# A change to a kernel

A Trainium2 kernel in raw Bass. Each change is traced through the code before it is run; then its result is given, and at the end why.

## The inputs

From the reference program:

~~~python
D_MODEL = 1024
BATCH = 1
SEQ = 512
DEPTH = 2
F_WIDTH = D_MODEL
F_GROUP_DIM = 128
F_GROUPS = F_WIDTH // F_GROUP_DIM
RET_HEADS = 4
RET_DK = D_MODEL // RET_HEADS
RET_DV = D_MODEL // RET_HEADS
RET_QK = RET_HEADS * RET_DK
RET_V = RET_HEADS * RET_DV
CHUNK = 128
ROPE_BASE = 10000.0
DECAY_OFFSET_FWD = 0.0
DECAY_OFFSET_BWD = 0.5
D_FF = 2816
CONV_WIDTH = 3
N_MOD = 6
EPS = 1e-6
IN_SIZES = (F_WIDTH, RET_QK, RET_QK, RET_V, RET_V, D_MODEL, D_MODEL)
D_IN = F_WIDTH + 2 * RET_QK + 2 * RET_V + 2 * D_MODEL
DEPTH_2 = 1
CTX_LEN = 256
GRID_W = 64
N_MOD_2 = 9
M_HEADS = 4
M_HD = 128
M_W = M_HEADS * M_HD
CONV_W = 3
POOL_WINDOWS = (2, 4, 8, 16)
POOL_GROUPS = len(POOL_WINDOWS)
POOL_W = 512
POOL_GW = POOL_W // POOL_GROUPS
MIX_W = M_W + POOL_W
M_COLS = 3 * M_W + 4 * M_HEADS
IN_COLS = M_COLS + POOL_W
_drawn_inputs = setup_inputs
def setup_inputs(seed=0):
    out = dict(first_inputs(seed))
    for name, value in second_inputs(seed + 1).items():
        if name != "x":
            out[name + "_2"] = value
    return out
def setup_inputs(seed=0):
    import zlib
    import numpy as np
    out = dict(_drawn_inputs(seed))
    spreads = {}
    factors = {'norm1_g': 6.387,
     'norm2_g': 5.009,
     'conv_b': 5.343,
     'conv_b_2': 3.691,
     'i_bias_2': 8.0,
     'head_norm_2': 4.978}
    for name, (base, spread) in spreads.items():
        noise = np.random.default_rng([zlib.crc32(name.encode()), seed]).standard_normal(out[name].shape)
        drawn = base * np.exp(spread * noise) if base else spread * noise
        out[name] = __import__('jax').numpy.asarray(drawn.astype(out[name].dtype))
    for name, factor in factors.items():
        out[name] = (out[name] * factor).astype(out[name].dtype)
    return out
~~~

## The kernel

This version passes the check below. Parts that the changes do not touch are left out, as marked.

~~~python
from contextlib import ExitStack
import numpy as np
import concourse.bass as bass
from concourse import mybir
F32 = mybir.dt.float32
F32R = mybir.dt.float32r
ALU = mybir.AluOpType
ACT = mybir.ActivationFunctionType
S = 512
C = 256
D = 1024
DT = 8
FF = 2816
NH = 4
EPS = 1e-6
GATE_ROWS = 36
NS = 4
NW = 3
AHEAD = 2
# ... lines 20 to 37 left out
        self.upto = {}
class Signal:
    def __init__(self, name, sem, plan, step=1):
        self.name, self.sem, self.step, self.n = name, sem, step, 0
# ... lines 42 to 44 left out
    def up(self, *names):
        self.n += self.step
        for name in names:
            self.value[name] = self.n
        return self.step
# ... lines 50 to 55 left out
    def wait_ge(self, signal, *name):
        value = signal.at(name)
        if self.passed.get(signal.name, 0) < value:
            self.passed[signal.name] = value
            self.e.wait_ge(signal.sem, value)
# ... lines 61 to 70 left out
    def hand(self, i, signal, *freed):
        self.freed[i] = (signal, freed)
    def take(self, lane, name, signal, *freed):
        i = self.n % self.size
        self.n += 1
        self.wait(lane, i)
        before = self.freed[i]
        self.freed[i] = (signal, freed)
        self.place[name] = i, before and (before[0].name, before[1])
        return i
# ... lines 81 to 92 left out
        self.n, self.d, self.done = 16, 0, {("ada", 0, 0), ("ada", 0, 1)}
# ... lines 94 to 115 left out
        for _ in range(2 if self.d == 0 else 1):
            self.half_step()
    def need(self, *job):
        while job not in self.done:
            self.step()
    def tick(self):
        if self.whole and self.n < len(MODS) and self.vectors(self.n) == 1:
            self.step()
        else:
            self.half_step()
        self.beside()
# ... lines 127 to 137 left out
def program(nc, ws, wm, xT, cT, params, cond, consts, max_rows, out, plan):
    dry, chunks, upto = plan.dry, plan.chunks, plan.upto
    signals = {}
    ctx = ExitStack()
    with ctx:
# ... lines 143 to 145 left out
        def sb(name, shape, dt=F32, stack=None):
            return (stack or ctx).enter_context(nc.sbuf_tensor(name, shape, dt))
        mm = signal("mm")
        whi, hi, ev, sq = (signal(n) for n in ("whi", "hi", "ev", "sq"))
        wlo, lo, dv, ssq, modv = (signal(n) for n in ("wlo", "lo", "dv", "ssq", "modv"))
        plo, pssq, power, padd, pw = (signal(n) for n in ("plo", "pssq", "pow", "padd", "pw"))
# ... lines 152 to 158 left out
        stage = sb("stage", [128, NS, 1024])
        WH = sb("WH", [128, NW, 1024], F32R)
        WL = sb("WL", [128, NW, 1024], F32R)
        HH = sb("HH", [128, DT, S], F32R)
        HL = sb("HL", [128, DT, S], F32R)
        GH = sb("GH", [128, NSLOT, S], F32R)
        GL = sb("GL", [128, NSLOT, S], F32R)
        GHf = GH[:, :, :].rearrange("p a b -> p (a b)")
        GLf = GL[:, :, :].rearrange("p a b -> p (a b)")
        X = sb("X", [128, DT, S])
        Z = sb("Z", [128, DT, S])
        SCR = sb("SCR", [128, 7, S])
        SSQ = sb("SSQ", [128, S])
        PAR = sb("PAR", [128, NP])
        MOD = sb("MOD", [128, 2, 48])
        MOD2 = sb("MOD2", [128, 72, 2])
        AB = sb("AB", [128, 8])
        V4 = sb("V4", [128, 8])
        HM = sb("HM", [128, 4])
        OC = sb("OC", [128, 3])
        IDN = sb("IDN", [128, 128])
# ... lines 180 to 182 left out
        RC = sb("RC", [128, 8])
# ... lines 184 to 188 left out
        CB = sb("CB", [128, 2, 1024], stack=st1)
# ... lines 190 to 194 left out
        GC = sb("GC", [128, 10, GATE_ROWS])
# ... lines 196 to 203 left out
        PS = [ctx.enter_context(nc.psum_tensor(f"ps{i}", [128, S], F32)) for i in range(8)]
        STAT, DEN = PS[6], PS[7]
        banks = Ring("banks", 6, plan)
        sa = Ring("sa", 4, plan)
        sd = Ring("sd", 3, plan)
        sn = Ring("sn", 2, plan)
        def SA(*name):
            return SCR[:, sa.of(*name), :]
        def SD(*name):
            return SCR[:, 4 + sd.of(*name), :]
        def SN(*name):
            return SCR[:, 5 + sn.of(*name), :]
        def bank(*name):
            return PS[banks.of(*name)]
        def par(name, i, n=1):
            return PAR[:, PCOLS[name] + i:PCOLS[name] + i + n]
        def slot(i, n=S):
            return GH[:, i, 0:n], GL[:, i, 0:n]
        def hx(k, n=S):
            return HH[:, k, 0:n], HL[:, k, 0:n]
# ... lines 224 to 230 left out
        def xx(t):
# ... lines 232 to 261 left out
            return T[:, 12, :].rearrange("p (t c g) -> p t c g", c=16, g=8)[:, :, :, g]
        def middle_from(p):
            return transform(p, 64, 65).to_broadcast([128, 4, 16])
        def transform(p, a, b):
            return p[:, 0:264].rearrange("p (t c) -> p t c", c=66)[:, :, a:b]
        MIDDLE = GHf[:, 13 * S:15 * S]
        HELD = tuple(T[:, 2:4, :].rearrange("p a b -> p (a b)") for T in (HH, HL))
# ... lines 269 to 280 stand in the diff
        def split_done(i):
            if chunks[i][0][0] == "poolm" and chunks[i][0][2] == 0:
                return whi, "w", i
            return wlo, "w", i
        def reciprocal(g):
            return (SCR[:, 5, :], SCR[:, 6, :], SSQ[:, :], TAB[:, 1280:1792])[g]
        WOB = [0, 1, 4, 5, 2, 3, 0, 1]
# ... lines 288 to 323 left out
        def tensor(e):
            pe = Lane(e)
            cur = {"n": -1, "used": 8}
            def block(*specs):
                if cur["used"] + len(specs) > 8:
                    cur["n"] += 1
                    cur["used"] = 0
                    if dry:
                        chunks.append([])
                if dry:
                    chunks[cur["n"]].extend(specs)
                if cur["used"] == 0:
                    pe.wait_ge(*split_done(cur["n"]))
# ... lines 337 to 343 stand in the diff
                e.matmul(o, wh, mh, start=start, stop=False, **more)
                e.matmul(o, wh, ml, start=False, stop=False, **more)
                return e.matmul(o, wl, mh, start=False, stop=stop, **more)
            def ended(inst, *names):
                inst.then_inc(mm.sem, mm.up(*names, ("w", cur["n"])))
                for name in names:
                    upto[name] = cur["n"]
            def done(inst, *names):
                inst.then_inc(mm.sem, mm.up(*names))
                for name in names:
                    upto[name] = cur["n"]
            def take_bank(name, freed_by, *freed):
                return PS[banks.take(pe, name, freed_by, *freed)]
            def lin(name, nk, spec, mov, o, ready=None, bg=True, lows=lo):
                for k in range(nk):
                    if ready:
                        pe.wait_ge(lows, *ready(k))
                    wh, wl = block(spec(k))
                    inst = mm3(o, wh, wl, *mov(k), k == 0, k == nk - 1)
                    if k == nk - 1:
                        ended(inst, name)
                    elif cur["used"] == 8:
                        ended(inst)
                if bg:
                    walk.tick()
            def lin2(names, specs, mov, outs, norm):
                close()
                for k in range(8):
                    mh, ml = mov(k)
                    blocks = [block(*[spec(k) for spec in specs])]
                    pairs = [(blocks[0][0][:, a:a + 128], blocks[0][1][:, a:a + 128]) for a in (0, 128)]
                    pe.wait_ge(hi, "h", norm, k)
# ... lines 376 to 386 left out
            def several(names, spec, mov, tiles, norm):
                close()
                for k in range(8):
                    mh, ml = mov(k)
                    parts = []
                    for i in range(len(names)):
                        wh, wl = block(spec(i, k))
                        parts.append((wh, wl, cur["n"], cur["used"] == 8))
                    upto[(norm, k)] = cur["n"]
                    pe.wait_ge(hi, "h", norm, k)
# ... lines 397 to 410 left out
            stat = {"free": None, "sums": None}
            def stat_free():
                if stat["free"]:
                    s, name = stat["free"]
                    pe.wait_ge(s, *name)
            def warm(n):
                pe.wait_ge(dv, "ones")
                i = banks.n % 6
                banks.wait(pe, i)
                for _ in range(n):
                    e.matmul(PS[i][:, :], ONR[:, 0:1].to_broadcast([128, 128]), ONR[:, 0:1].to_broadcast([128, S]), start=True, stop=True)
# ... lines 422 to 439 left out
            def spread(col, t):
                return e.matmul(STAT[:, t * 128:t * 128 + 128], col.to_broadcast([128, 128]), IDN[:, :], start=True, stop=True)
# ... lines 442 to 603 left out
            def conv_ffn(l):
# ... lines 605 to 615 left out
                def up(c):
                    p = take_bank(("up", l, c), dv, "up", l, c)
                    lin(("up", l, c), 8, lambda k: ("ffn_up", l, k * 128, c * 128), hx, p[:, :])
                for half in range(2):
                    for jj in range(11):
                        j0 = half * 11 + jj
# ... lines 622 to 643 left out
            def ada_norm(j, col, n, alone=0):
                k = ("an", j, col)
                walk.need("mod", 0, 3 * j)
                walk.need("mod", 0, 3 * j + 1)
                yield
                if k not in TILE_SUMS:
                    warm(alone)
                    rms_first(k, n, 0, 7)
                warm(alone)
                yield
                rms_last(k, n, dv, "aff", k, 7)
                warm(alone)
                yield
                for _ in range(DT):
                    yield
# ... lines 659 to 670 left out
            def out_alone(j, more):
# ... lines 672 to 674 left out
                def x_of(t):
                    p = take_bank(("xs", k, t), ev, "out+", k, t)
                    pe.wait_ge(*((dv, "out+", ("ao", 0, 0), t) if j == 1 else (ev, "out+", ("ao", 1, 0), t)))
                    e.matmul(p[:, :], IDN[:, :], X[:, t, :], start=True, stop=False)
                def plus(t):
                    pe.wait_ge(dv, "out", k, t)
                    done(e.matmul(bank("xs", k, t)[:, :], IDN[:, :], SD("out", k, t), start=False, stop=True), ("xs", k, t))
                def tile_sum(t):
                    a = ("an",) + more
                    pe.wait_ge(*((ssq, "pair", a, t) if t < 6 else (sq, "sq", a, t)))
                    for c in range(4):
                        at = slice(c * 128, c * 128 + 128)
                        inst = e.matmul(DEN[:, c:c + 1], SA("sq", a, t)[:, at] if t else SSQ[:, at], OC[:, 0:1],
                                        start=t == 0 and c == 0, stop=t == 7, skip_group_check=True)
                    done(inst, ("sum", a, t), *([("ss", a)] if t == 7 else []))
# ... lines 690 to 699 left out
                if more:
                    for t in (2, 6, 4, 7):
                        if t == 6:
                            warm(3)
                        tile_sum(t)
            def closing_norm():
# ... lines 706 to 709 left out
                rms_last(k, S, dv, "fin", 7)
                yield
                for _ in range(DT):
                    yield
                yield from ada_norm(0, 0, S)
            def swiglu(who, f, half, n, mov, ready):
# ... lines 716 to 721 stand in the diff
                        lin2([("sa", who, half, jj), ("sb", who, half, jj)],
                             [lambda k, c=c: ("ffn_w_in", f, k * 128, c * 128) for c in (j0, 22 + j0)], mov,
                             [p0[:, 0:n], p1[:, 0:n]], ready)
                    else:
                        lin(("sa", who, half, jj), 8, lambda k: ("ffn_w_in", f, k * 128, j0 * 128), mov, p0[:, 0:n])
                        p1 = take_bank(("sb", who, half, jj), dv, "sb", who, half, jj)
                        lin(("sb", who, half, jj), 8, lambda k: ("ffn_w_in", f, k * 128, (22 + j0) * 128), mov, p1[:, 0:n])
                if (who, half) == ("c", 1):
                    walk.pace = (1, 1)
                for nn in range(8):
                    p = take_bank(("sd", who, half, nn), dv if half else ev, "sd", who, half, nn)
                    lin(("sd", who, half, nn), 11, lambda k: ("ffn_w_out", f, (half * 11 + k) * 128, nn * 128),
# ... lines 734 to 765 left out
            for k in range(8):
                wh, wl = block(*[("w_in2", 0, k * 128, 512 + q * 128) for q in range(4)])
# ... lines 768 to 787 left out
            for h in range(NH):
                px = take_bank(("ux", h), dv, "ux", h)
                pc = take_bank(("uc", h), dv, "uc", h)
                for k in range(8):
                    wh, wl = block(("w_in2", 0, k * 128, h * 128))
# ... lines 793 to 800 left out
            for k in range(8):
                wh, wl = block(*[("w_in2", 0, k * 128, 512 + q * 128) for q in range(4)])
# ... lines 803 to 810 left out
            def columns_of_gates():
# ... lines 812 to 814 left out
                for c in range(10):
                    src = T3[:, c * 128:c * 128 + 128] if c < 6 else T1[:, (c - 4) * 128:(c - 3) * 128]
# ... lines 817 to 826 left out
            for k in range(8):
                wh, wl = block(*[("w_in2", 0, k * 128, 1552 + q * 128) for q in range(4)])
# ... lines 829 to 908 left out
            def pool_mean(g):
# ... lines 910 to 912 left out
                for t in range(4):
                    ph, _ = block(*[("poolm", g, t * 128, q * 128) for q in range(4)])
# ... lines 915 to 942 left out
            def early(*units):
                for nn, k in units:
# ... lines 945 to 953 left out
                    wh, wl = block(("w_out2", 0, k * 128, nn * 128))
# ... lines 955 to 1010 left out
            normalize(NH - 1, 0)
            early((2, 0), (2, 1), (2, 2))
            normalize(NH - 1, 1)
            early((2, 4), (2, 5), (2, 6), (2, 7))
            head_sums(NH - 1)
            early(*[(3, k) for k in (0, 1, 2, 4, 5, 6, 7)])
# ... lines 1017 to 1034 stand in the diff
            act = Lane(e)
            at = {"w": 0}
            def weights(name=None, ahead=AHEAD):
                want = -1 if name is None else upto.get(name, -1)
                while at["w"] <= min(want + ahead, len(chunks) - 1):
                    i = at["w"]
                    src, wh, _ = low_stage(i)
                    if split_done(i)[0] is wlo and chunks[i][0][0] == "poolm":
# ... lines 1043 to 1049 stand in the diff
                        e.activation(wh[:, 0:512], SD("wsum", *of), ACT.Copy)
                        e.activation(wh[:, 512:1024], src[:, 512:1024], ACT.Copy).then_inc(whi.sem, whi.up(("w", i)))
                    else:
                        act.wait_ge(landed[i % NS], "w", i)
                        if chunks[i][0][0] == "w_middle" and chunks[i][0][1]:
                            act.wait_ge(mm, "yr", 0, 7)
                        elif chunks[i][0][0] == "w_q" and chunks[i][0][1] == 0:
                            act.wait_ge(mm, "og", 3)
                        e.activation(wh, src, ACT.Copy).then_inc(whi.sem, whi.up(("w", i)))
# ... lines 1059 to 1063 left out
            def mod_work(m, d):
                which, l, v, d = MODS[m]
                if which == "cond":
                    b, w = mod_buffer(m)
                    act.wait_ge(modl[b], "m", m)
                    act.wait_ge(modv, "ada", 1, 5)
                    e.activation(CB[:, d, :], w, ACT.Silu).then_inc(ev.sem, ev.up(("cond", d)))
            walk = Walk(load=mod_load, work=mod_work)
            def high(dst, src, *name, **more):
                e.activation(dst, src, ACT.Identity if "bias" in more else ACT.Copy, **more).then_inc(hi.sem, hi.up(name))
            def take(name, freed_by, *freed):
                return SCR[:, sa.take(act, name, freed_by, *freed), :]
            def square(k, t, src, n, first=False):
                if first:
                    if k in FIRST_SQUARE:
                        act.wait_ge(mm, "ss", FIRST_SQUARE[k])
                    e.activation(SSQ[:, 0:n], src, ACT.Square).then_inc(sq.sem, sq.up(("sq", k, t)))
                else:
                    T = take(("sq", k, t), *((mm, "ss", k) if k in IN_TURN and t == (1 if k[0] == "r" else 7) else added_by(k, t)))
                    e.activation(T[:, 0:n], src, ACT.Square).then_inc(sq.sem, sq.up(("sq", k, t)))
# ... lines 1084 to 1086 left out
            def affine_one(k, t, n, dst, bias):
                act.wait_ge(dv, "aff", k, t)
# ... lines 1089 to 1298 left out
            def ada_norm(j, col, n, dst):
                walk.need("mod", 0, 3 * j)
                walk.need("mod", 0, 3 * j + 1)
                yield
                yield
                yield
                for t in range(DT):
                    affine_one(("an", j, col), t, n, dst, lambda t: MOD2[:, 24 * j + t, col:col + 1])
                    yield
# ... lines 1308 to 1321 left out
            def out_alone(j, more):
                k = ("ao", j, 0)
                walk.need("mod", 0, 3 * j + 2)
                def bring(t):
                    act.wait_ge(mm, "xs", k, t)
                    e.activation(X[:, t, :], bank("xs", k, t)[:, :], ACT.Copy).then_inc(ev.sem, ev.up(("out+", k, t)))
                for t in range(DT) if more else ():
                    if t in (1, 3, 5):
                        act.wait_ge(mm, "xs", k, t)
                        square(("an",) + more, t, bank("xs", k, t)[:, :], S)
                        if t < 5:
                            bring(t)
                    else:
                        act.wait_ge(*out_added(k, t))
                        square(("an",) + more, t, X[:, t, :], S, first=t == 0)
                for t in (5,) if more else (1, 3, 5):
                    bring(t)
# ... lines 1339 to 1361 left out
                    e.activation(T, bank("sa", who, half, jj)[:, 0:n], ACT.Silu).then_inc(ev.sem, ev.up(("sa", who, half, jj)))
# ... lines 1363 to 1495 left out
            def exponents(h, c, d):
                a, b = spans(c, d)
                _, rest = diagonal(c, d, b - a)
                if rest.stop > rest.start:
# ... lines 1500 to 1502 left out
                    e.activation(weights_of(h, c, d)[:, rest], maximum(h, d)[:, a:b][:, rest], ACT.Exp, scale=-1.0,
                                 bias=GC[:, c, 32 * d + h:32 * d + h + 1]).then_inc(ev.sem, ev.up(("e", h, c, d)))
            def masked_exponents(h, c, d):
                a, b = spans(c, d)
                dd, _ = diagonal(c, d, b - a)
# ... lines 1508 to 1621 left out
                denominators(h)
                sums_out(h, 0)
                sums_out(h, 1)
            weights(("early", 1, 7), ahead=2)
            weights(("early", 2, 7))
            head_squares(NH - 1)
# ... lines 1628 to 1635 stand in the diff
                act.wait_ge(dv, "hn2", NH - 1)
# ... lines 1637 to 1646 stand in the diff
        def vector(e):
            dve = Lane(e)
            at = {"w": 0}
            def weights(name=None, ahead=AHEAD):
                want = -1 if name is None else upto.get(name, -1)
                while at["w"] <= min(want + ahead, len(chunks) - 1):
                    i = at["w"]
                    src, wh, wl = low_stage(i)
                    of = folded_weights(i)
                    if chunks[i][0][0] == "poolm":
                        if split_done(i)[0] is wlo:
                            dve.wait_ge(landed[i % NS], "w", i)
                            dve.wait_ge(mm, "w", i - NW)
                            e.tensor_copy(wh, src).then_inc(wlo.sem, wlo.up(("w", i)))
                    elif of:
# ... lines 1662 to 1664 left out
                        e.tensor_tensor(wl[:, 512:1024], src[:, 512:1024], wh[:, 512:1024].bitcast(F32), ALU.subtract).then_inc(
                            wlo.sem, wlo.up(("w", i)))
                    elif chunks[i][0][0] == "w_middle":
                        part = slice(64, 128)
                        dve.wait_ge(whi, "w", i)
                        e.tensor_tensor(wl[part, :], src[part, :], wh[part, :].bitcast(F32), ALU.subtract).then_inc(
                            wlo.sem, wlo.up(("w", i)))
                    else:
                        dve.wait_ge(whi, "w", i)
                        e.tensor_tensor(wl, src, wh.bitcast(F32), ALU.subtract).then_inc(wlo.sem, wlo.up(("w", i)))
                    at["w"] += 1
            def mod_work(m, d):
# ... lines 1677 to 1680 left out
                if which == "ada":
                    dve.wait_ge(ev, "silu")
                    bias, res = par("adab", l * 48 + v * 8 + t), MOD[:, l, v * 8 + t:v * 8 + t + 1]
                else:
                    dve.wait_ge(ev, "cond", d)
                    bias, res = par("bmod", v * 16 + 2 * t + d), MOD2[:, v * 8 + t, d:d + 1]
                dve.wait_ge(modl[b], "m", m)
                parts = [(w, CB[:, d, :], w)]
                if d:
                    dve.wait_ge(modv, "m", m, 0, 1)
                if d < walk.vectors(m) - 1:
                    parts = [(w[:, a:a + 512], CB[:, d, a:a + 512], PS[7][:, :]) for a in (0, 512)]
                    if MODS[m - 1][0] == "mod":
                        dve.wait_ge(modv, "m", m - 1, 0, 1)
                for i, (a, b, products) in enumerate(parts):
                    if i:
                        dve.wait_ge(modv, "m", m, d, 0)
                    e.tensor_tensor_reduce(out=products, in0=a, in1=b, scale=1.0, scalar=res if i else bias, op0=ALU.mult,
                                           op1=ALU.add, accum_out=res).then_inc(
                                               modv.sem, modv.up(("m", m), ("m", m, d, i), (which, l, v)))
            walk = Walk(work=mod_work)
            def made(inst, *name):
                inst.then_inc(dv.sem, dv.up(name))
            def take(name, freed_by, *freed):
                return SCR[:, 4 + sd.take(dve, name, freed_by, *freed), :]
# ... lines 1706 to 1708 left out
            def low_of(dst, src, high_part, scalar, op, *name):
                dve.wait_ge(hi, *name)
                e.scalar_tensor_tensor(out=dst, in0=src, scalar=scalar, in1=high_part.bitcast(F32), op0=op,
                                       op1=ALU.subtract).then_inc(lo.sem, lo.up(name))
# ... lines 1713 to 1717 left out
                e.tensor_tensor(SSQ[:, 0:n], SSQ[:, 0:n], SA("sq", k, t)[:, 0:n], ALU.add).then_inc(
                    ssq.sem, ssq.up(("sum", k, t)))
            def pair_of_squares(k, t, n):
                A = SA("sq", k, t) if t else SSQ
                dve.wait_ge(sq, "sq", k, t + 1)
                e.tensor_tensor(A[:, 0:n], A[:, 0:n], SA("sq", k, t + 1)[:, 0:n], ALU.add).then_inc(
                    ssq.sem, ssq.up(("pair", k, t)))
# ... lines 1725 to 1730 left out
                made(e.tensor_scalar(V4[:, 0:nt], sums[:, 0:nt], EPS, None, ALU.add), "eps", k)
# ... lines 1732 to 1753 left out
            def scale_of(k, mod, gain):
                made(e.scalar_tensor_tensor(out=AB[:, :], in0=mod, scalar=1.0, in1=gain, op0=ALU.add, op1=ALU.mult), "ab", k)
            def token_mix(l):
# ... lines 1757 to 1849 left out
                for n in range(8):
# ... lines 1851 to 1853 left out
                    A, B = bank("ya", l, n), SA("yb", l, n)
# ... lines 1855 to 1960 left out
            def conv_ffn(l):
# ... lines 1962 to 1973 left out
                for half in range(2):
                    for jj in range(11):
# ... lines 1976 to 1990 left out
                        A, B = SA("up", l, j0), SA("up", l, 22 + j0)
# ... lines 1992 to 2017 left out
            def ada_norm(j, col, n, src, dst):
                k = ("an", j, col)
                walk.need("mod", 0, 3 * j)
                walk.need("mod", 0, 3 * j + 1)
                dve.wait_ge(modv, "mod", 0, 3 * j + 1)
                scale_of(k, MOD2[:, 24 * j + 8:24 * j + 16, col], par("npre", j * 8, 8))
                last_square(k, n)
                yield
                rms_first(k, n)
                yield
                yield
                dve.wait_ge(dv, "ab", k)
                if k != ("an", 0, 1):
                    dve.wait_ge(*x_written(k))
                if k == ("an", 2, 0):
                    dve.wait_ge(ev, "out+", ("ao", 1, 0), 5)
                yield from affine_steps(k, n, src, dst, lambda t: AB[:, t:t + 1], lambda t: MOD2[:, 24 * j + t, col:col + 1])
# ... lines 2035 to 2111 left out
                    made(e.tensor_tensor(T, bank("sb", who, half, jj)[:, 0:n], T, ALU.mult), "sb", who, half, jj)
# ... lines 2113 to 2277 left out
            def both_directions(h):
                A = SN("dn", h, 0)
# ... lines 2280 to 2288 left out
            def head_norm(h):
                A = SN("dn", h, 0)
# ... lines 2291 to 2378 left out
            weights(("early", 1, 7), ahead=2)
            for d in range(2):
                normalize(NH - 1, d)
            both_directions(NH - 1)
            weights(("early", 2, 7))
            rms_first(("hn", NH - 1), S)
            head_norm(NH - 1)
# ... lines 2386 to 2400 stand in the diff
        def gpsimd(e):
            pool = Lane(e)
            def root(k, n):
                nt = n // 128
                pool.wait_ge(dv, "eps", k)
                pool.wait_ge(dv, "ones")
                if NORMS.index(k):
                    pool.wait_ge(mm, "bc", NORMS[NORMS.index(k) - 1])
                e.tensor_tensor(V4[:, 4:4 + nt], V4[:, 0:nt], HM[:, 0:nt], ALU.pow).then_inc(power.sem, power.up((k,)))
            def add_square(k, t):
                pool.wait_ge(sq, "sq", k, t)
# ... lines 2412 to 2414 left out
                e.tensor_tensor(SSQ[:, :], SSQ[:, :], SA("sq", k, t), ALU.add).then_inc(pssq.sem, pssq.up(("sum", k, t)))
            def out_one(j, col, n, xt, t):
# ... lines 2417 to 2419 left out
                e.tensor_tensor(xt(t), xt(t), T, ALU.add).then_inc(padd.sem, padd.up(("out+", k, t)))
            def out(j, col, n, xt):
                root(("ao", j, col), n)
                for t in range(0, DT, 2):
                    out_one(j, col, n, xt, t)
            def low(dst, src, high_part, *name):
                pool.wait_ge(hi, *name)
                e.tensor_tensor(dst, src, high_part.bitcast(F32), ALU.subtract).then_inc(plo.sem, plo.up(name))
# ... lines 2428 to 2430 left out
            def weight_sums(l, n):
                i = upto["yf", l, n]
                w = stage[:, i % NS, :]
                before = sd.before("wsum", l, n)
                if before:
                    pool.wait_ge(signals[before[0]], *before[1])
                pool.wait_ge(landed[i % NS], "w", i)
# ... lines 2438 to 2462 left out
            def ada_norm(j, col, n):
                yield
                root(("an", j, col), n)
                yield
                yield
                for t in range(DT):
                    yield
# ... lines 2470 to 2505 left out
            root(("an", 1, 1), C)
            def weighed_low(h, c):
                for d in range(2):
                    a, b = spans(c, d)
                    es = 14 + WEIGHED[h, c, d] % 4
                    low(GL[:, es, 0:b - a], weights_of(h, c, d)[:, 0:b - a], GH[:, es, 0:b - a], "e", h, c, d)
            for h in range(NH):
                for c in range(6):
                    weighed_low(h, c)
# ... lines 2515 to 2522 stand in the diff
            nch = len(chunks)
            def mod_load(m):
                b, w = mod_buffer(m)
                if m >= 6:
                    sp.wait_ge(modv, "m", mod_before(m))
                e.dma_start(w, wm[m]).then_inc(modl[b].sem, modl[b].up(("m", m)))
            def load(i):
                if i >= NS:
                    sp.wait_ge(*split_done(i - NS))
                e.dma_start(stage[:, i % NS, :], ws[i]).then_inc(landed[i % NS].sem, landed[i % NS].up(("w", i)))
            for t in range(4):
                e.dma_start(X[:, t, :], xT[t]).then_inc(x_in[t].sem, x_in[t].up(("x",)))
            e.dma_start(CB[:, 0, :], cond).then_inc(cond_in.sem, cond_in.up(("cond",)))
            e.dma_start(PAR[:, :], params).then_inc(par_in.sem, par_in.up(("par",)))
            for m in range(6):
                mod_load(m)
                if m == 1:
                    e.dma_start(IDN[:, :], consts[:, 0:128]).then_inc(idn_in.sem, idn_in.up(("idn",)))
# ... lines 2541 to 2550 left out
            for i in range(6, nch):
# ... lines 2552 to 2555 left out
                if i == select_at:
                    sp.wait_ge(lo, "h", ("an", 1, 1), 7)
# ... lines 2558 to 2561 left out
            for t in range(DT):
                s = out_added(("ao", 2, 0), t)
                sp.wait_ge(*s)
                e.dma_start(out[t], X[:, t, :]).then_inc(stored.sem, stored.up(("out",)))
# ... lines 2566 to 2569 left out
        NORMS = [("n1", 0), *[("r", 0, h) for h in range(NH)], ("n2", 0),
# ... lines 2571 to 2575 left out
        FIRST_SQUARE = {k: before for before, k in zip(NORMS, NORMS[1:])}
        SLOTS_FREE = {("c", 0): ("dn", 1, 1, 7), ("x", 0): ("sd", "c", 0, 7), ("x", 1): ("sd", "x", 0, 7),
                      ("c", 1): ("sd", "x", 1, 7), ("y", 0): ("sum", 3, 5, 1), ("y", 1): ("sd", "y", 0, 7)}
        def low_by(who):
            return plo if who == "c" else lo
        TILE_SUMS = {("an", 2, 0)}
        def added_by(k, t):
            if k in TILE_SUMS:
                return (ssq, "pair", k, t - 1) if t % 2 and t < 7 else (mm, "sum", k, t)
            return (pssq if k == ("an", 0, 0) and t % 2 else ssq), "sum", k, t
        def out_added(k, t):
# ... lines 2587 to 2592 stand in the diff
        block = ctx.enter_context(nc.Block())
        block.tensor(tensor)
        block.sync(sync)
        block.scalar(scalar)
        block.vector(vector)
        block.gpsimd(gpsimd)
def constants():
# ... lines 2600 to 2627 left out
    for g, win in enumerate((2, 4, 8, 16)):
        def window(n):
            m = np.zeros((n, n))
            lo, hi = win // 2, win - 1 - win // 2
# ... lines 2632 to 2639 left out
def kernel(x, c, norm1_g, norm2_g, ada_w, ada_b, w_in, w_fourier, w_ret, w_out, ffn_up, conv_w, conv_b,
# ... lines 2641 to 2645 left out
    A = lambda a: np.ascontiguousarray(a)
# ... lines 2647 to 2678 left out
    src = {"w_in": A(w_in), "w_rows": A(wf[:, :, :64]).reshape(2, 512, 1024), "w_mirror": mirror.reshape(2, 512, 1024),
# ... lines 2680 to 2715 left out
~~~

## The check

Each version is built for the chip and then run in the instruction-level simulator with its race detector on. The run must end, and the outputs must be finite and agree with the reference within bounds. A version can fail by a data race, a semaphore race, a deadlock, NaN or inf, wrong values, a read of memory that it has not written, or a refusal by the build. The simulator fills memory that was never written with NaN and refuses most reads of bytes that still belong to an earlier tile.

## Change 1, to the kernel above

~~~diff
--- before.py
+++ after.py
@@ -269,12 +269,33 @@
         def held(i):
             a = i * 128
             return HELD[0][:, a:a + 128], HELD[1][:, a:a + 128]
+        def early_up(i):
+            a = upto.get("early_up")
+            return i - a if a is not None and 0 <= i - a < 3 else None
+        def operands(i):
+            q = early_up(i)
+            if q is None:
+                return WH[:, i % NW, :], WL[:, i % NW, :]
+            a = (12 + 2 * q) * S
+            return GHf[:, a:a + 1024], GLf[:, a:a + 1024]
+        def operands_free(i):
+            if early_up(i) is not None:
+                return mm, "sum", NH - 1, 5, 1
+            i -= NW
+            while early_up(i) is not None:
+                i -= NW
+            return mm, "w", i
+        def half(s):
+            return slice(256 * s, 256 * s + 256)
+        LAST_OUT = [1, 4]
+        def half_stat(k, s):
+            return (DEN if s else STAT) if k[0] == "ao" else STAT if s else bank("stat", k)
         def low_stage(i):
             if chunks[i][0][0] == "w_q" and chunks[i][0][1] == 0:
                 return stage[:, i % NS, :], *HELD
             if chunks[i][0][0] == "w_middle":
                 return stage[:, i % NS, :], MIDDLE, MIDDLE
-            return stage[:, i % NS, :], WH[:, i % NW, :], WL[:, i % NW, :]
+            return stage[:, i % NS, :], *operands(i)
         def folded_weights(i):
             name, l, _, q = chunks[i][0]
             return (l, q // 128) if name == "w_rows" else None
@@ -337,7 +358,8 @@
                 a = cur["used"] * 128
                 cur["used"] += len(specs)
                 b = cur["used"] * 128
-                return WH[:, cur["n"] % NW, a:b], WL[:, cur["n"] % NW, a:b]
+                wh, wl = operands(cur["n"])
+                return wh[:, a:b], wl[:, a:b]
             def close():
                 cur["used"] = 8
             def mm3(o, wh, wl, mh, ml, start, stop, **more):
@@ -716,6 +738,11 @@
                 upto["ticks", who, half] = walk.ticks
                 for jj in range(11):
                     j0 = half * 11 + jj
+                    if who == "y" and ready and jj < 2:
+                        if jj:
+                            p1 = take_bank(("sb", who, half, jj), dv, "sb", who, half, jj)
+                            lin(("sb", who, half, jj), 8, lambda k: ("ffn_w_in", f, k * 128, (22 + j0) * 128), mov, p1[:, 0:n])
+                        continue
                     p0 = take_bank(("sa", who, half, jj), ev, "sa", who, half, jj)
                     if jj == 0 and ready:
                         p1 = take_bank(("sb", who, half, jj), dv, "sb", who, half, jj)
@@ -1017,18 +1044,136 @@
             rms_last(("hn", NH - 1), S, dv, "hn1", NH - 1)
             early(*[(4, k) for k in (0, 1, 2, 4, 5, 6, 7)])
             early(*[(nn, 3) for nn in range(5)])
-            for nn in range(5, 8):
+            for nn in range(5, 7):
                 if nn < 6:
                     pe.wait_ge(dv, "nrm", NH - 1, nn - 4)
                 else:
                     pe.wait_ge(ev, "wo", nn - 6)
                 lin(("wo", nn), 8, lambda k: ("w_out2", 0, k * 128, nn * 128), hx, PS[WOB[nn]][:, :])
-            for nn in range(2, 8):
+            k1, k2 = ("ao", 1, 0), ("an", 2, 0)
+            def out_sums(s):
+                pe.wait_ge(*added_by(k1, 6))
+                if s == 0:
+                    stat_free()
+                p = half_stat(k1, s)
+                for t in (2 * s, 2 * s + 1):
+                    e.matmul(p[:, t:t + 1], SSQ[:, t * 128:t * 128 + 128], OC[:, 0:1], start=t == 2 * s, stop=False,
+                             skip_group_check=True)
+                pe.wait_ge(sq, "sq", k1, 7, s)
+                for t in (2 * s, 2 * s + 1):
+                    inst = e.matmul(p[:, t:t + 1], SA("sq", k1, 7)[:, t * 128:t * 128 + 128], OC[:, 0:1], start=False, stop=True,
+                                    skip_group_check=True)
+                done(inst, ("ss", k1, s), *([("ss", k1)] if s else []))
+            def half_spread(k, s):
+                pe.wait_ge(power, k, s)
+                for t in (2 * s, 2 * s + 1):
+                    inst = e.matmul(half_stat(k, s)[:, t * 128:t * 128 + 128], V4[:, 4 + t:5 + t].to_broadcast([128, 128]), IDN[:, :],
+                                    start=True, stop=True)
+                done(inst, ("bc", k, s), *([("bc", k)] if s else []))
+            def x_of(t, s):
+                if s == 0:
+                    take_bank(("xs", k1, t), ev, "out+", k1, t)
+                    pe.wait_ge(dv, "out+", ("ao", 0, 0), t)
+                else:
+                    pe.wait_ge(ev, "out+", k1, t, 0)
+                e.matmul(bank("xs", k1, t)[:, half(s)], IDN[:, :], X[:, t, half(s)], start=True, stop=False)
+            def plus(t, s):
+                pe.wait_ge(dv, "out", k1, t, s)
+                done(e.matmul(bank("xs", k1, t)[:, half(s)], IDN[:, :], SD("out", k1, t, s)[:, 0:256], start=False, stop=True),
+                     ("xs", k1, t, s))
+            def tile_sum(t, s):
+                pe.wait_ge(sq, "sq", k2, t, s)
+                if s == 0 and t == 0:
+                    take_bank(("stat", k2), dv, "aff", k2, 7, 0)
+                for c in range(2):
+                    inst = e.matmul(half_stat(k2, s)[:, 2 * s + c:2 * s + c + 1], SA("sq", k2, t, s)[:, c * 128:c * 128 + 128], OC[:, 0:1],
+                                    start=t == 0 and c == 0, stop=t == 7, skip_group_check=True)
+                done(inst, ("sum", k2, t, s), *([("ss", k2, s)] if t == 7 else []), *([("ss", k2)] if t == 7 and s else []))
+            pe.wait_ge(ev, "wo", 2)
+            held_blocks = []
+            for s in range(2):
+                for k in range(8):
+                    if s == 0:
+                        held_blocks.append((*block(("w_out2", 0, k * 128, 7 * 128)), cur["n"]))
+                    wh, wl, chunk = held_blocks[k]
+                    inst = mm3(PS[LAST_OUT[s]][:, 0:256], wh, wl, *(x[:, half(s)] for x in hx(k)), k == 0, k == 7)
+                    if k == 7:
+                        done(inst, ("wo", 7, s), *([("wo", 7), ("w", chunk)] if s else []))
+                    elif s and held_blocks[k + 1][2] != chunk:
+                        done(inst, ("w", chunk))
+                    if s and k == 3:
+                        out_sums(0)
+            walk.tick()
+            for nn in range(3, 7):
                 banks.hand(WOB[nn], ev, "wo", nn)
-            out_alone(1, (2, 0))
-            for _ in ada_norm(2, 0, S, 4):
-                pass
-            swiglu("y", 1, 0, S, hx, ("an", 2, 0))
+            for s in range(2):
+                banks.hand(LAST_OUT[s], ev, "wo", 7, s)
+            x_of(1, 0)
+            half_spread(k1, 0)
+            x_of(3, 0)
+            out_sums(1)
+            x_of(5, 0)
+            warm(2)
+            plus(1, 0)
+            plus(3, 0)
+            half_spread(k1, 1)
+            tile_sum(0, 0)
+            tile_sum(1, 0)
+            x_of(1, 1)
+            plus(5, 0)
+            tile_sum(2, 0)
+            tile_sum(3, 0)
+            x_of(3, 1)
+            warm(3)
+            tile_sum(4, 0)
+            tile_sum(6, 0)
+            tile_sum(5, 0)
+            warm(2)
+            tile_sum(7, 0)
+            x_of(5, 1)
+            plus(1, 1)
+            tile_sum(0, 1)
+            plus(3, 1)
+            tile_sum(1, 1)
+            warm(3)
+            half_spread(k2, 0)
+            tile_sum(2, 1)
+            plus(5, 1)
+            tile_sum(3, 1)
+            close()
+            upto["early_up"] = cur["n"] + 1
+            firsts = [("sa", "y", 0, 0), ("sb", "y", 0, 0), ("sa", "y", 0, 1)]
+            tiles = [take_bank(name, ev if name[0] == "sa" else dv, *name) for name in firsts]
+            parts = []
+            for s in range(2):
+                for k in range(8):
+                    if s == 0:
+                        parts.append([(*block(("ffn_w_in", 1, k * 128, c * 128)), cur["n"], cur["used"] == 8) for c in (0, 22, 1)])
+                    mh, ml = (x[:, half(s)] for x in hx(k))
+                    pe.wait_ge(hi, "h", k2, k, s)
+                    for (wh, wl, _, _), p in zip(parts[k], tiles):
+                        e.matmul(p[:, half(s)], wh, mh, start=k == 0, stop=False)
+                        e.matmul(p[:, half(s)], wl, mh, start=False, stop=False)
+                    pe.wait_ge(lo, "h", k2, k, s)
+                    for name, (wh, _, chunk, full), p in zip(firsts, parts[k], tiles):
+                        inst = e.matmul(p[:, half(s)], wh, ml, start=False, stop=k == 7)
+                        if s and k == 7:
+                            done(inst, name, ("w", chunk))
+                        elif s and full:
+                            done(inst, ("w", chunk))
+                    if s == 0 and k == 0:
+                        tile_sum(4, 1)
+                        tile_sum(6, 1)
+                    elif s == 0 and k == 1:
+                        tile_sum(5, 1)
+                    elif s == 0 and k == 2:
+                        tile_sum(7, 1)
+                    elif s == 0 and k == 5:
+                        half_spread(k2, 1)
+            close()
+            walk.tick()
+            stat["free"] = (dv, ("aff", k2, 7, 1))
+            swiglu("y", 1, 0, S, hx, firsts)
             swiglu("y", 1, 1, S, hx, None)
             out_alone(2, None)
         def scalar(e):
@@ -1043,7 +1188,7 @@
                         at["w"] += 1
                         continue
                     if i >= NW:
-                        act.wait_ge(mm, "w", i - NW)
+                        act.wait_ge(*operands_free(i))
                     of = folded_weights(i)
                     if of:
                         act.wait_ge(pw, "wsum", *of)
@@ -1628,8 +1773,8 @@
             head_norm(NH - 1)
             for i in range(4):
                 sa.hand(i, lo, "mix", NH - 1)
-            for nn in range(8):
-                weights(("wo", nn))
+            for nn in range(7):
+                weights(("wo", nn), ahead=AHEAD if nn < 5 else 2 * nn - 7)
                 if nn > 4:
                     walk.tick()
                 act.wait_ge(mm, "wo", nn)
@@ -1637,10 +1782,60 @@
                 e.activation(Z[:, nn, :], PS[WOB[nn]][:, :], ACT.Copy).then_inc(ev.sem, ev.up(("wo", nn)))
                 act.wait_ge(ev, "wo", nn)
                 square(("ao", 1, 0), nn, Z[:, nn, :], S, first=nn == 0)
-            out_alone(1, (2, 0))
+            k1, k2 = ("ao", 1, 0), ("an", 2, 0)
+            def square_half(t, s):
+                T = take(("sq", k2, t, s), mm, "sum", k2, t, s)[:, 0:256]
+                if t in (1, 3, 5):
+                    act.wait_ge(mm, "xs", k1, t, s)
+                    src = bank("xs", k1, t)[:, half(s)]
+                else:
+                    act.wait_ge(*half_added(t, s))
+                    src = X[:, t, half(s)]
+                e.activation(T, src, ACT.Square).then_inc(sq.sem, sq.up(("sq", k2, t, s)))
+            def bring(t, s):
+                act.wait_ge(mm, "xs", k1, t, s)
+                e.activation(X[:, t, half(s)], bank("xs", k1, t)[:, half(s)], ACT.Copy).then_inc(
+                    ev.sem, ev.up(("out+", k1, t, s), *([("out+", k1, t)] if s else [])))
+            def high_half(t, s):
+                act.wait_ge(dv, "aff", k2, t, s)
+                high(hx(t)[0][:, half(s)], SD("aff", k2, t, s)[:, 0:256], "h", k2, t, s, bias=MOD2[:, 48 + t, 0:1])
+            walk.tick()
+            T = take(("sq", k1, 7), mm, "ss", k1)
+            for s in range(2):
+                act.wait_ge(mm, "wo", 7, s)
+                e.activation(Z[:, 7, half(s)], PS[LAST_OUT[s]][:, 0:256], ACT.Copy).then_inc(
+                    ev.sem, ev.up(("wo", 7, s), *([("wo", 7)] if s else [])))
+                act.wait_ge(ev, "wo", 7, s)
+                e.activation(T[:, half(s)], Z[:, 7, half(s)], ACT.Square).then_inc(sq.sem, sq.up(("sq", k1, 7, s)))
+            square_half(0, 0)
+            square_half(1, 0)
+            bring(1, 0)
+            square_half(2, 0)
+            square_half(3, 0)
+            bring(3, 0)
+            square_half(4, 0)
+            square_half(6, 0)
+            square_half(5, 0)
+            bring(5, 0)
+            square_half(7, 0)
+            square_half(0, 1)
+            square_half(1, 1)
+            bring(1, 1)
+            square_half(2, 1)
+            square_half(3, 1)
+            bring(3, 1)
             act.wait_ge(mm, "wo", 7)
-            for _ in ada_norm(2, 0, S, hx):
-                pass
+            high_half(0, 0)
+            square_half(4, 1)
+            high_half(1, 0)
+            square_half(6, 1)
+            square_half(5, 1)
+            square_half(7, 1)
+            bring(5, 1)
+            for t in range(2, DT):
+                high_half(t, 0)
+            for t in range(DT):
+                high_half(t, 1)
             swiglu("y", 1, 0, S, zx)
             swiglu("y", 1, 1, S, zx)
             out_alone(2, None)
@@ -2386,15 +2581,74 @@
             head_low(NH - 1)
             for i in range(3):
                 sd.hand(i, lo, "mix", NH - 1)
-            for nn in range(8):
-                weights(("wo", nn))
+            for nn in range(7):
+                weights(("wo", nn), ahead=AHEAD if nn < 5 else 2 * nn - 7)
                 if nn > 4:
                     walk.tick()
-                if 0 < nn < 7:
+                if nn:
                     add_square(("ao", 1, 0), nn, S)
-            out_alone(1, 1.0, (2, 0))
-            for _ in ada_norm(2, 0, S, xx, hx):
-                pass
+            k1, k2 = ("ao", 1, 0), ("an", 2, 0)
+            def rms_half(k, s):
+                before = NORMS[NORMS.index(k) - 1]
+                dve.wait_ge(mm, "ss", k, s)
+                dve.wait_ge(power, *((before,) if k == k1 else (before, s)))
+                made(e.tensor_scalar(V4[:, 2 * s:2 * s + 2], half_stat(k, s)[:, 2 * s:2 * s + 2], EPS, None, ALU.add), "eps", k, s)
+            def out_half(t, s):
+                T = take(("out", k1, t, s), *((mm, "xs", k1, t, s) if t in (1, 3, 5) else half_added(t, s)))[:, 0:256]
+                dve.wait_ge(mm, "bc", k1, s)
+                dve.wait_ge(dv, "rc", k1)
+                e.scalar_tensor_tensor(out=T, in0=Z[:, t, half(s)], scalar=RC[:, t:t + 1], in1=half_stat(k1, s)[:, half(s)], op0=ALU.mult,
+                                       op1=ALU.mult).then_inc(dv.sem, dv.up(("out", k1, t, s)))
+            def last_half(s):
+                dve.wait_ge(dv, "out", k1, 7, s)
+                e.tensor_tensor(X[:, 7, half(s)], X[:, 7, half(s)], SD("out", k1, 7, s)[:, 0:256], ALU.add).then_inc(
+                    dv.sem, dv.up(("out+", k1, 7, s), *([("out+", k1, 7)] if s else [])))
+            def affine_half(t, s):
+                T = take(("aff", k2, t, s), lo, "h", k2, t, s)[:, 0:256]
+                dve.wait_ge(mm, "bc", k2, s)
+                dve.wait_ge(dv, "ab", k2)
+                dve.wait_ge(dv, "out+", k1, 7, s)
+                dve.wait_ge(ev, "out+", k1, 5, s)
+                made(e.scalar_tensor_tensor(out=T, in0=X[:, t, half(s)], scalar=AB[:, t:t + 1], in1=half_stat(k2, s)[:, half(s)],
+                                            op0=ALU.mult, op1=ALU.mult), "aff", k2, t, s)
+            def low_half(t, s):
+                hh, hl = (x[:, half(s)] for x in hx(t))
+                low_of(hl, SD("aff", k2, t, s)[:, 0:256], hh, MOD2[:, 48 + t, 0:1], ALU.add, "h", k2, t, s)
+            walk.need("mod", 0, 8)
+            walk.tick()
+            dve.wait_ge(modv, "mod", 0, 7)
+            made(e.scalar_tensor_tensor(out=RC[:, :], in0=MOD2[:, 40:48, 0], scalar=1.0, in1=par("npost", 8, 8),
+                                        op0=ALU.mult, op1=ALU.mult), "rc", k1)
+            scale_of(k2, MOD2[:, 56:64, 0], par("npre", 16, 8))
+            rms_half(k1, 0)
+            out_half(0, 0)
+            out_half(1, 0)
+            rms_half(k1, 1)
+            for t in range(2, DT):
+                out_half(t, 0)
+            last_half(0)
+            for t in range(3):
+                out_half(t, 1)
+            rms_half(k2, 0)
+            for t in range(3, 6):
+                out_half(t, 1)
+            affine_half(0, 0)
+            out_half(6, 1)
+            affine_half(1, 0)
+            low_half(0, 0)
+            out_half(7, 1)
+            last_half(1)
+            for t in range(2, DT):
+                affine_half(t, 0)
+                low_half(t - 1, 0)
+                if t == 4:
+                    rms_half(k2, 1)
+            affine_half(0, 1)
+            low_half(7, 0)
+            for t in range(1, DT):
+                affine_half(t, 1)
+                low_half(t - 1, 1)
+            low_half(7, 1)
             swiglu("y", 1, 0, S, zx)
             swiglu("y", 1, 1, S, zx)
             out_alone(2, 0.5, None)
@@ -2515,8 +2769,29 @@
                     if c == 3 and h:
                         root(("hn", h - 1), S)
             root(("hn", NH - 1), S)
-            out(1, 0, S, xx)
-            root(("an", 2, 0), S)
+            k1, k2 = ("ao", 1, 0), ("an", 2, 0)
+            def half_root(k, s):
+                before = NORMS[NORMS.index(k) - 1]
+                pool.wait_ge(dv, "eps", k, s)
+                pool.wait_ge(mm, "bc", *((before,) if k == k1 else (before, s)))
+                e.tensor_tensor(V4[:, 4 + 2 * s:6 + 2 * s], V4[:, 2 * s:2 * s + 2], HM[:, 0:2], ALU.pow).then_inc(
+                    power.sem, power.up((k, s), *([(k,)] if s else [])))
+            def out_half(t, s):
+                pool.wait_ge(dv, "out", k1, t, s)
+                e.tensor_tensor(X[:, t, half(s)], X[:, t, half(s)], SD("out", k1, t, s)[:, 0:256], ALU.add).then_inc(
+                    padd.sem, padd.up(("out+", k1, t, s), *([("out+", k1, t)] if s else [])))
+            half_root(k1, 0)
+            out_half(0, 0)
+            half_root(k1, 1)
+            out_half(2, 0)
+            out_half(4, 0)
+            out_half(6, 0)
+            out_half(0, 1)
+            out_half(2, 1)
+            half_root(k2, 0)
+            out_half(4, 1)
+            out_half(6, 1)
+            half_root(k2, 1)
             out(2, 0, S, xx)
         def sync(e):
             sp = Lane(e)
@@ -2587,6 +2862,8 @@
             if k[1] and t in (1, 3, 5):
                 return ev, "out+", k, t
             return (padd if t % 2 == 0 else dv), "out+", k, t
+        def half_added(t, s):
+            return padd if t % 2 == 0 else dv, "out+", ("ao", 1, 0), t, s
         def x_written(k):
             return {("an", 0, 0): (dv, "fin", 7), ("an", 1, 0): (dv, "out+", ("ao", 0, 0), 7),
                     ("an", 1, 1): (dv, "out+", ("ao", 0, 1), 7), ("an", 2, 0): (dv, "out+", ("ao", 1, 0), 7)}[k]
~~~

### Trace

1. Hunks in order.
- Shared helpers: `early_up`, `operands` and `operands_free` put three weight chunks into GH/GL slots 12 to 17. `half_stat` picks STAT, DEN or a ring bank. `low_stage` and `block` follow `operands`.
- `swiglu` on PE skips jj 0 and half of jj 1 for "y".
- PE tail: wo 7 in halves in banks 1 and 4, `out_sums`, half-width `x_of`/`plus`/`tile_sum`/`half_spread`, then the first three up products.
- ACT, DVE and Pool tails: the same work by halves; weight look-ahead 3 and 5 at nn 5 and 6.
- `half_added` names the new increments.

2. Weight chunks. Let chunks N5, N6, N7 be those ending wo 5, 6, 7. `close()` and `upto["early_up"] = cur["n"] + 1` give a = N7+1. The firsts take 8*3 = 24 single blocks, so exactly chunks a, a+1, a+2. GH ranges are (12+2q)*512 plus 1024: slots 12-13, 14-15, 16-17. Slot 17 exists because `14 + WEIGHED[...] % 4` reaches it.

3. Does a later chunk overwrite a live WH slot? Chunk a+3 has slot a%3, that of a-3 = N5; `operands_free` goes from a (early) to N5 and waits `mm, "w", N5`. Chunk a+4 waits N6, a+5 waits N7, a+6 waits a+3. Those are the last users of each slot.

4. Are GH slots 12 to 17 free? ACT waits `mm, "sum", NH - 1, 5, 1`, the last weighed product of the last head, for slots 14 to 17. DVE's GL write waits `whi` and inherits it. Other users of slots 12 and 13, and the slots of `zx`, are in lines left out.

5. Does look-ahead deadlock? At nn=5 ACT loads up to N5+3 = a: N7 waits for chunk N4, whose last two blocks are k=0 and k=1 of wo 5 on PE, which needs no chunk after N5. At nn=6 it reaches N6+5 = a+3, needing w N5 (raised last on PE in wo 6, at k=1) and `landed`, whose load waits for wlo of N7. DVE makes N7 at its own nn=5 step, ahead 3, before anything of nn=6. PE's wo 6 needs ev wo 0 and the split of N6, which ACT and DVE make before nn=5. It closes.

6. Banks for wo 7. WOB[1] = 1 and WOB[2] = 4; `pe.wait_ge(ev, "wo", 2)` covers both copies out. Hands: nn 3 to 6 give banks 5, 2, 3, 0 and `LAST_OUT` gives 1, 4: all six. Chunk release of the held blocks is on the s=1 pass, at a chunk change or at k=7; earlier `("w", n)` values are overwritten by the later one.

7. `out_sums(0)` runs inside s=1 at k=3, waits ssq sum 6 and sq 7 half 0. DVE adds squares 1 to 6 (`if nn`), ACT writes `T[:, half(0)]` after mm wo 7 0. Columns 0, 1 go to STAT, 2, 3 to DEN. start=True at the first column clears the bank's bits, so the next column overwrites and the later matmuls add, as the PSUM page of the Trainium skill describes. PS[4] is another bank.

8. DEN is PS[7], also the scratch of `mod_work`. Could DVE's `walk.need("mod", 0, 8)` write it beside `out_sums(1)`? Only vectors with `d < walk.vectors(m) - 1` use it; the vector counts are left out, so no fault can be shown here.

9. Bank ring on PE: xs 1, xs 3, xs 5, stat, sa 0, sb 0, sa 1 are seven takes on six banks. The seventh reuses xs 1's bank and waits ev `("out+", k1, 1)`, incremented in `bring(1, 1)`, which ACT reaches before `high_half(0, 0)`. `warm` uses only the next untaken bank, after `banks.wait`.

10. `x_of(t, 1)` starts a group in the bank where half 0 lies. Does it clear live sums? Half 0 is stopped, and `pe.wait_ge(ev, "out+", k1, t, 0)` means both ACT reads are finished; only bits clear. X half 1 is rewritten by `bring(t, 1)` after `plus`.

11. STAT is reused by `tile_sum(0, 1)`. Readers of k1 half 0 are `out_half(t, 0)`. The sum waits sq (0,1), which waits padd out+ (0,1), which waits dv out (0,1), issued after out (7,0) on DVE with a later dv value. Ordered. Sums at columns 2, 3 precede the spread at columns 256 to 511, which waits power, hence `rms_half(k2, 1)`. The ring stat bank and DEN have the same chain.

12. V4. `rms_half(k2, 0)` rewrites columns 0, 1 after power (k1, 0); Pool rewrites 4, 5 after `mm, "bc", k1, 0`. Half 1 uses 2, 3 and 6, 7. The final norm's names `(k,)`, bc k2 and ss k2 are incremented on s=1.

13. The sa ring (4) on ACT: sq k1 7, then (0,0),(1,0),(2,0),(3,0). (3,0) waits ss k1; (4,0) waits sum (0,0); (7,0) waits sum (3,0); (0,1) waits sum (4,0); (3,1) waits sum (7,0); (4,1),(6,1),(5,1),(7,1) wait sums (0..3,1). PE issues each sum earlier than anything needing the waiting square. sum (3,1) stands before the firsts; sums (4,1), (6,1) need only hi/lo (0,0), and `high_half(0, 0)` precedes square (4,1) on ACT.

14. The sd ring (3) on DVE. out (3,0) waits padd (0,0); (4,0) waits xs (1,0); (0,1) waits xs (5,0); (2,1) waits out+ (7,0), issued just before by `last_half(0)`. out (4,1) waits xs (1,1): PE's plus (1,1) follows x_of (5,1), needing bring (5,0), available. aff (0,0) waits xs (3,1). aff (1,0) waits xs (5,1), which needs out (5,1) and PE past half_spread(k2,0), whose eps comes before out (3,1). out (7,1) reuses aff (0,0)'s slot and waits lo (0,0), issued just before. aff (3,0) waits lo (1,0), aff (4,0) waits out+ (7,1), both earlier.

15. Crossing at sum (7,1): PE gives it after firsts k=2, needing hi and lo (2,0). DVE issues low (2,0) at t=3 and asks for ss (k2,1) only at t=4. ACT's high (2,0) follows bring (5,1) and square (7,1), needing sum (3,1) and out+ (7,1). No cycle. Spread (k2,1) at k=5 needs low (5,0), issued at t=6, before aff (0,1).

16. X and Z ordering. affine half 0 reads even tiles after bc k2 0, which follows every sum and so every padd; odd tiles are covered by ev out+ 5 s and tile 7 by dv out+ 7 s. Z[:, 7, half(s)] reaches `out_half` through sq, ss, eps, power, bc of the same half.

17. HH rewriting: ACT waits `mm, "wo", 7` before `high_half(0, 0)`; low parts wait hi. MOD2 indexes 40:48, 56:64 and 48+t are v 5, 7, 6; npost 8 and npre 16 match j=1 and j=2. DVE waits modv v 7.

18. Firsts: wh·mh, wl·mh, wh·ml are the three products; each half starts at k=0, and on s=1 the start clears bits of a finished half. ("w", chunk) is raised for full chunks at blocks 7, 15, 23 in the s=1 pass. `swiglu` then makes sb y 0 1 before jj 2. ACT and DVE consume the same bank names.

19. Operands: Pool touches only X, SCR and V4 in SBUF; each DVE instruction has one PSUM tensor at most; every output stays in one bank.

20. No fault was found. The riskiest access is the early weights in GH slots 12 to 17; `return mm, "sum", NH - 1, 5, 1` closes it as far as the printed users show. The next risk is the web of ring waits, where steps 13 to 15 find an order. The forecast is a pass, with doubt from lines left out on slots 12 and 13, DEN and the walk.

Verdict before the run: it passes the check (chance of passing: 80 in 100).

### Result

The version passed the check. It also gave the right result on a Trainium2 chip.

## Why change 1 passed

A near version failed with a data race:

~~~text
PsumBankConflict: PSUM bank conflict (core 0): Activation READ(ps1) and the earlier PE WRITE(ps1) both use PSUM bank 1, partitions 0-31, and nothing orders them: the earlier instruction is PE instruction #12788 and engine Activation is only synchronized with PE instructions through #12776.
Prior Instruction I-14241 :  PE Matmult out=[dt.float32@ps1_set+256:[[512, 128], [1, 256]]] in=[dt.float32r@HH_set+1792:[[4096, 128], [1, 256]], dt.float32r@WL_set+128:[[3072, 128], [1, 128]]] start_tensor_calc=False stop_tensor_calc=False tile_size=(128, 128) tile_position=(0, 0) 
[cut]
~~~

From that version to this one (the hunks that bear on the fault; 6 others are left out):

~~~diff
--- before.py
+++ after.py
@@ -288,4 +288,7 @@
         def half(s):
             return slice(256 * s, 256 * s + 256)
+        LAST_OUT = [1, 4]
+        def half_stat(k, s):
+            return (DEN if s else STAT) if k[0] == "ao" else STAT if s else bank("stat", k)
         def low_stage(i):
             if chunks[i][0][0] == "w_q" and chunks[i][0][1] == 0:
@@ -1079,9 +1084,11 @@
             def tile_sum(t, s):
                 pe.wait_ge(sq, "sq", k2, t, s)
+                if s == 0 and t == 0:
+                    take_bank(("stat", k2), dv, "aff", k2, 7, 0)
                 for c in range(2):
-                    inst = e.matmul(DEN[:, 4 + 2 * s + c:5 + 2 * s + c], SA("sq", k2, t, s)[:, c * 128:c * 128 + 128], OC[:, 0:1],
+                    inst = e.matmul(half_stat(k2, s)[:, 2 * s + c:2 * s + c + 1], SA("sq", k2, t, s)[:, c * 128:c * 128 + 128], OC[:, 0:1],
                                     start=t == 0 and c == 0, stop=t == 7, skip_group_check=True)
                 done(inst, ("sum", k2, t, s), *([("ss", k2, s)] if t == 7 else []), *([("ss", k2)] if t == 7 and s else []))
-            pe.wait_ge(ev, "wo", 1)
+            pe.wait_ge(ev, "wo", 2)
             held_blocks = []
             for s in range(2):
@@ -1090,5 +1097,5 @@
                         held_blocks.append((*block(("w_out2", 0, k * 128, 7 * 128)), cur["n"]))
                     wh, wl, chunk = held_blocks[k]
-                    inst = mm3(PS[WOB[7]][:, half(s)], wh, wl, *(x[:, half(s)] for x in hx(k)), k == 0, k == 7)
+                    inst = mm3(PS[LAST_OUT[s]][:, 0:256], wh, wl, *(x[:, half(s)] for x in hx(k)), k == 0, k == 7)
                     if k == 7:
                         done(inst, ("wo", 7, s), *([("wo", 7), ("w", chunk)] if s else []))
@@ -1098,6 +1105,8 @@
                         out_sums(0)
             walk.tick()
-            for nn in range(2, 8):
+            for nn in range(3, 7):
                 banks.hand(WOB[nn], ev, "wo", nn)
+            for s in range(2):
+                banks.hand(LAST_OUT[s], ev, "wo", 7, s)
             x_of(1, 0)
             half_spread(k1, 0)
@@ -1795,5 +1804,5 @@
             for s in range(2):
                 act.wait_ge(mm, "wo", 7, s)
-                e.activation(Z[:, 7, half(s)], PS[WOB[7]][:, half(s)], ACT.Copy).then_inc(
+                e.activation(Z[:, 7, half(s)], PS[LAST_OUT[s]][:, 0:256], ACT.Copy).then_inc(
                     ev.sem, ev.up(("wo", 7, s), *([("wo", 7)] if s else [])))
                 act.wait_ge(ev, "wo", 7, s)
~~~

The weak place is the last output tile. PE computes it in two halves, and ACT copies half 0 out as soon as `act.wait_ge(mm, "wo", 7, s)` passes for s = 0, while PE still accumulates half 1. `LAST_OUT = [1, 4]` keeps this right: `PS[LAST_OUT[s]][:, 0:256]` puts the halves in different banks on both engines. `pe.wait_ge(ev, "wo", 2)` frees both, since WOB[1] = 1 and WOB[2] = 4, and the two `banks.hand(LAST_OUT[s], ev, "wo", 7, s)` calls pass them on.

The near version used `PS[WOB[7]][:, half(s)]`, bank 1 for both halves. Its message names a PE write at `ps1_set+256` with `HH_set+1792` = 3*512 + 256, so half 1 of k = 3, with the WL operand: the twelfth matmul of that half. ACT was synchronized only through #12776, and #12788 is twelve later, so #12776 is likely the end of half 0. The ACT instruction is not printed; it is likely the copy of half 0.

The rule is in the message and in the PSUM page of the Trainium skill: two engines must not be in one bank and quadrant at once, disjoint columns included.

The trace in hindsight. The forecast was right. Step 19 has a slip that does not change its conclusion: it says that Pool touches only X, SCR and V4, but `half_root` also reads `HM[:, 0:2]`. HM is in SBUF too, so Pool still stays out of PSUM. 

Step 6 came nearest: it found banks 1 and 4, the wait that frees them and the hands, all of which recount correctly. It treated them as an ownership matter and did not ask whether ACT's read of half 0 meets PE's write of half 1. Step 7 said "PS[4] is another bank" only about the sums. Step 10 did ask the same-bank question, for the xs banks. Step 20 named the GH weight slots as the riskiest access, not this place.

The ring counts of steps 13 to 15 recount correctly. The pass settles, for the simulator and this run, the doubts on slots 12 and 13 (step 4) and DEN (step 8), which rested on left-out lines.

To carry over. When a change splits one PSUM tile into column halves so that one engine reads the first while PE still writes the second, check that the halves lie in different banks or that a wait separates read and write; disjoint columns are not enough.
